# A change to a kernel

A Trainium2 kernel in raw Bass. Each change is traced through the code before it is run; then its result is given, and at the end why.

## The inputs

From the reference program:

~~~python
D_MODEL = 2048
BATCH = 1
SEQ = 256
DEPTH = 2
N_META = 16
GRID_W = 64
EPS = 1e-6
NA_HEADS = 8
NA_DIM = 128
NA_WIDTH = NA_HEADS * NA_DIM
WIN_H = 8
WIN_W = 16
NA_QB = 16
NA_KSPAN = NA_QB + WIN_W
ML_HEADS = 4
ML_QK = 128
ML_V = 256
ML_QK_WIDTH = ML_HEADS * ML_QK
ML_WIDTH = ML_HEADS * ML_V
ML_CHUNK = 64
MIX_WIDTH = NA_WIDTH + ML_WIDTH
EVEN_SIZES = (NA_WIDTH, NA_WIDTH, NA_WIDTH, ML_QK_WIDTH, ML_QK_WIDTH, ML_WIDTH, ML_WIDTH, 4 * ML_HEADS)
EVEN_IN = 3 * NA_WIDTH + 2 * ML_QK_WIDTH + 2 * ML_WIDTH + 4 * ML_HEADS
GLA_HEADS = 4
GLA_DK = 256
GLA_DV = 512
GLA_KW = GLA_HEADS * GLA_DK
GLA_VW = GLA_HEADS * GLA_DV
GLA_RANK = 16
GLA_TAU = 16.0
GLA_CHUNK = 64
ODD_SIZES = (GLA_KW, GLA_KW, GLA_VW, GLA_VW, GLA_RANK, GLA_RANK)
ODD_IN = 2 * GLA_KW + 2 * GLA_VW + 2 * GLA_RANK
D_FF = 5632
CONV_W = 3
N_EVEN = (DEPTH + 1) // 2
N_ODD = DEPTH // 2
kernel_name = 'hybrid_natten_mlstm_gla_encoder'
_drawn_inputs = setup_inputs
def setup_inputs(seed: int = 0) -> dict:
    key = jax.random.key(seed)
    ks = jax.random.split(key, 24)
    nrm = lambda kk, shape, scale: jax.random.normal(kk, shape, jnp.float32) * scale
    gain = lambda kk, shape: 1.0 + nrm(kk, shape, 0.02)
    f_bias = jnp.linspace(3.0, 6.0, ML_HEADS, dtype=jnp.float32)
    zeros_h = jnp.zeros((ML_HEADS,), jnp.float32)
    gate_offset = jnp.concatenate([zeros_h, f_bias, zeros_h, f_bias])
    return {
        'x': nrm(ks[0], (BATCH, SEQ, D_MODEL), 1.0),
        'meta_tokens': nrm(ks[1], (N_META, D_MODEL), 1.0),
        'norm_mix': gain(ks[2], (DEPTH, D_MODEL)),
        'norm_ffn': gain(ks[3], (DEPTH, D_MODEL)),
        'ab_w_in': nrm(ks[4], (N_EVEN, D_MODEL, EVEN_IN), D_MODEL ** -0.5),
        'ab_gate_bias': nrm(ks[5], (N_EVEN, 4 * ML_HEADS), 0.01) + gate_offset,
        'ab_q_gain': gain(ks[6], (N_EVEN, NA_DIM)),
        'ab_k_gain': gain(ks[7], (N_EVEN, NA_DIM)),
        'ab_rel_bias': nrm(ks[8], (N_EVEN, NA_HEADS, 2 * WIN_H - 1, 2 * WIN_W - 1), 0.02),
        'ab_ml_gain': gain(ks[9], (N_EVEN, ML_WIDTH)),
        'ab_w_out': nrm(ks[10], (N_EVEN, MIX_WIDTH, D_MODEL), MIX_WIDTH ** -0.5),
        'c_w_in': nrm(ks[11], (N_ODD, D_MODEL, ODD_IN), D_MODEL ** -0.5),
        'c_gate_up': nrm(ks[12], (N_ODD, 2, GLA_RANK, GLA_KW), GLA_RANK ** -0.5),
        'c_gate_bias': nrm(ks[13], (N_ODD, 2, GLA_KW), 0.1),
        'c_head_gain': gain(ks[14], (N_ODD, GLA_VW)),
        'c_w_out': nrm(ks[15], (N_ODD, GLA_VW, D_MODEL), GLA_VW ** -0.5),
        'ffn_w_up': nrm(ks[16], (DEPTH, D_MODEL, 2 * D_FF), D_MODEL ** -0.5),
        'ffn_conv_w': nrm(ks[17], (DEPTH, CONV_W, 2 * D_FF), CONV_W ** -0.5),
        'ffn_conv_b': nrm(ks[18], (DEPTH, 2 * D_FF), 0.01),
        'ffn_w_down': nrm(ks[19], (DEPTH, D_FF, D_MODEL), D_FF ** -0.5),
    }
def setup_inputs(seed=0):
    import zlib
    import numpy as np
    out = dict(_drawn_inputs(seed))
    spreads = {}
    factors = {'ab_q_gain': 8.0,
     'ab_k_gain': 8.0,
     'ab_rel_bias': 49.058,
     'ab_ml_gain': 5.2,
     'c_gate_bias': 2.868,
     'c_head_gain': 19.691,
     'ffn_conv_b': 5.145,
     'norm_ffn': 4.345}
    for name, (base, spread) in spreads.items():
        noise = np.random.default_rng([zlib.crc32(name.encode()), seed]).standard_normal(out[name].shape)
        drawn = base * np.exp(spread * noise) if base else spread * noise
        out[name] = __import__('jax').numpy.asarray(drawn.astype(out[name].dtype))
    for name, factor in factors.items():
        out[name] = (out[name] * factor).astype(out[name].dtype)
    return out
~~~

## The kernel

This version passes the check below. Parts that the changes do not touch are left out, as marked.

~~~python
import numpy as np
import concourse.bass as bass
from concourse import mybir
from contextlib import ExitStack
F32 = mybir.dt.float32
F32R = mybir.dt.float32r
BF16 = mybir.dt.bfloat16
U16 = mybir.dt.uint16
ALU = mybir.AluOpType
ACT = mybir.ActivationFunctionType
AX = mybir.AxisListType
P = 128
D = 2048
KT = D // P
SEQ, META = 256, 16
# ... lines 16 to 55 left out
def build(nc, x, meta_tokens, norm_mix, norm_ffn, ab_w_in, ab_gate_bias, ab_q_gain, ab_k_gain,
# ... lines 57 to 93 left out
    for g, before in zip(gemms[1:], gemms):
# ... lines 95 to 99 left out
    with ctx:
# ... lines 101 to 114 left out
        ident = sb("ident", [P, P])
# ... lines 116 to 125 left out
        ntmp = sb("ntmp", [P, 4, T])
        rstd = sb("rstd", [P, T])
        zone = place["at"]
        TB = T * 4
        GE = 48 * T + 3 * D
        proj_all = sb("proj_all", [P, GE + 8 * T], at=zone)
        proj = proj_all[:, 0:48 * T].rearrange("p (k t) -> p k t", t=T)
        v_tok = sb("v_tok", [P, 3, D], at=zone + 48 * TB)
        M = zone + 48 * TB + 3 * D * 4
# ... lines 135 to 144 left out
        vm_ml = sb("vm_ml", [META, 2, P], at=zone + 4 * TB)
# ... lines 146 to 167 left out
        vm_na = sb("vm_na", [META, 2, P], at=M + 12 * TB)
# ... lines 169 to 181 left out
        v_r = sb("v_r", [P, D], F32R, at=zone + 48 * TB)
        vm = sb("vm", [META, 2, P], at=lmask_at + 7 * P * 2)
# ... lines 184 to 208 left out
        pm = [ps[:, 4 + b, :] for b in range(4)]
        names = {}
        def S(name):
            if name not in names:
                names[name] = ctx.enter_context(nc.semaphore(name))
            return names[name]
        landed = [S(f"weights_landed{j}") for j in range(4)]
        all_sems = """const_done ones_done half_in hi_half split_half meta_done meta_hi meta_ready ssq_ready ssq_spread gain_in param_in conv_in tail_in c_tail_in meta_in gup_in hi_done split_done used bank_free u_ready conv_mid gates_done
            silu_done mid_done mid_split act_chain dve_chain pool_chain xT_done h_dve h_act par_done par_evac
            sq_ready sq_added ss_ready rt_ready rs_ready x_hi act_ready n_ready tail_high tail_split tail_done tail_evac
            vt_done vt_copied qk_sq qk_ss qk_rt qk_ready rq_rt bias_ready
            na_scores na_biased na_max na_exp na_norm na_ptdone na_ptcopied na_pv na_stored mask_done tail_added
            last_used last_added out_last sel_copied row_high row_split gup_high gup_split tail_rhigh tail_rsplit v_low ml_ptlow na_ptlow gl_ah gl_al
            nm_scores nm_max nm_exp nm_norm nm_ptdone nm_ptcopied
            pads ml_forget ml_input ml_c ml_cbk ml_ln ml_nm ml_en ml_cols ml_colc ml_cb ml_scores ml_x_done ml_w_done ml_pn ml_used
            ml_ptdone ml_ptcopied ml_pv ml_stored ml_normed ml_made po_sq po_sum po_ss po_rt po_gate
            gu_mm gu_x gu_neg gu_ln gu_min b_done gl_kc gl_km gl_up gl_g gl_cp gl_pv gl_stored
            lmask_done qv_mask_done out_done out_evac out_sent sel_done""".split()
        for n in all_sems:
            S(n)
        def bcast(ap, n, at=1):
            dims = [list(v) for v in ap.ap]
            dims.insert(at, [0, n])
            return bass.AP(ap.tensor, ap.offset, dims)
        def parted(ap):
            dims = [list(v) for v in ap.ap]
            step, n = dims.pop()
            return bass.AP(ap.tensor, ap.offset, dims + [[step, 2], [2 * step, n // 2]])
        def strided(ap, dims):
            return bass.AP(ap.tensor, ap.offset, [list(ap.ap[0])] + dims)
        HEAD_AT = [0, 11, 24, 35]
        order = sorted((HEAD_AT[hd] + 2 * i, hd, i) for hd in range(GLA_HEADS) for i in range(1 + NL))
        units = [(hd, i) for _, hd, i in order]
        UNIT_AT = {t: u for u, (t, _, _) in enumerate(order)}
        steps = [(hd, i) for hd, i in units if i < NL]
        merges = [(hd, i) for hd, i in units if 2 <= i <= 7]
        def level_span(l):
            kind, H = LEVELS[l]
            if kind == "in":
                return (0, T) if H <= 8 else (META, T)
            return (0, META + P) if H == META else (0, T)
        def half_of(ap, l, right):
            H = LEVELS[l][1]
            t0, t1 = level_span(l)
            v = ap[:, :, t0:t1].rearrange("p a (g b) -> p a g b", b=2 * H)
            return v[:, :, :, H:2 * H] if right else v[:, :, :, 0:H]
        def total_of(ap, l, right):
            H = LEVELS[l][1]
            t0, t1 = level_span(l)
            v = ap[:, :, t0:t1].rearrange("p a (g b) -> p a g b", b=2 * H)
            r = 2 * H - 1 if right else H - 1
            v = v[:, :, :, r:r + 1]
            dims = [list(d) for d in v.ap]
            dims[-1] = [0, H]
            return bass.AP(v.tensor, v.offset, dims)
        def left_of(hd, side):
            b = 2 * hd if side == "q" else 8 + 2 * hd
            return proj[:, b:b + 2, :]
        def right_of(hd, side):
            return gl_e[:, hd % 2, 0 if side == "q" else 1, :, :]
        def merged(hd, i):
            return kc[:, merges.index((hd, i)) % 2, :, :] if (hd, i) in merges else left_of(hd, "k")
        def woven(hd, j, t0, n, H):
            x0 = (2 * hd + j) * T + t0
            y0 = GE + ((hd % 2) * 4 + j) * T + t0
            dims = [[GE + 8 * T, P], [2 * H, n // (2 * H)], [y0 - x0 + H, 2]]
            return bass.AP(proj_all, x0, dims if H == 1 else dims + [[1, H]])
        EDGE = T
        def o_tile(n):
            hd, e = n // 4, n % 4
            return proj[:, (2 * hd + e) if e < 2 else (8 + 2 * hd + e - 2), :]
        E_ML, E_NA = list(range(32, 40)), list(range(16, 24))
        GL_TICKS = 80
        GL_VT = {4 * (k + 1): (2 * k, 2 * k + 1) for k in range(8)}
        WEIGH = {21: 0, 22: 1, 23: 2, 25: 3, 33: 4, 34: 5, 35: 6, 36: 7, 45: 8, 46: 9, 47: 10, 48: 11,
                 56: 12, 57: 13, 58: 14, 59: 15}
        AT_SPLIT = {a + 2 * NL + 2: hd for hd, a in enumerate(HEAD_AT)}
        SQUARE = {26: 0, 37: 1, 49: 2, 60: 3}
        SUMMED = {t + 1: hd for t, hd in SQUARE.items()}
        SILU = {42: 0, 48: 1, 56: 2, 64: 3}
        MAKE = {t0 + k: n0 + k for t0, n0 in ((44, 0), (50, 4), (57, 8), (65, 12)) for k in range(4)}
        HIGH = {61: range(0, 4), 62: range(4, 8), 66: (8, 9), 67: (10, 11), 69: (12, 13), 70: (14, 15)}
        def before(t, table):
            return sum((len(v) if isinstance(v, tuple) else 1) for q, v in table.items() if q < t)
        NORM_V = [V_MIX, V_FFN, V_MIX + KT, V_FFN + KT]
        NORM_READY = [0, 32, 48, 80]
        NORM_EARLY = [0, 8, 12, 8]
        SOON = (1, 3)
        LATE, SOON_LATE = {6: 0, 7: 1}, {5: 0, 7: 1}
        PAIR_BANK = [4 if p % 3 == 0 else 6 if p % 3 == 1 else 2 for p in range(KT // 2)]
        FETCH_AFTER = {2: 1, 4: 2, 6: 3}
        TURN_AFTER = {0: (2,), 1: (3, 4), 2: (5,), 3: (6,), 4: (7,)}
        meta_ps = ps[:, 1, 0:2 * P].rearrange("p (j t k) -> p k j t", j=2, t=META)
        NORM_BEFORE = [None, "na_out", "down02", "gl_out1"]
        VT_COL = [1024 + P * n for n in range(8)] + [P * n for n in range(8)] + [P * n for n in range(16)]
        EVEN_TICKS = 104
        ROW_LO = 32
        EVEN_VT = {17: ((0, 0), (1, 1)), 18: ((2, 0), (3, 1)), 28: ((4, 1),), 29: ((5, 1),), 30: ((6, 1),), 31: ((7, 1),),
                   78: ((8, 0), (9, 1)), 87: ((10, 3),), 88: ((11, 3),), 89: ((12, 3),), 95: ((13, 3),), 97: ((14, 3),), 99: ((15, 3),)}
        CB0 = 10
        MIX0, UNIT, PER_HEAD = 15, 3, 9
        WEIGH0 = MIX0 + 11
        SIGMOID = {42: 0, 43: 1, 44: 2, 45: 3}
        GATED = {46: 0, 48: 1, 50: 2, 58: 3}
        QK_AT = {t: k for k, t in enumerate((61, 62, 65, 66, 69, 70, 73, 74))}
        BIAS0 = 70
        QK_FIRST = 61
        RQ0, META0 = 76, 78
        NA_AT = {t: n for n, t in enumerate((79, 80, 81, 82, 83, 87, 88, 89, 90, 92, 93, 94, 95, 96, 97, 98))}
        WEIGH_AT = {t + 4: n // 2 for t, n in NA_AT.items() if n % 2}
        NA_HIGH = {88: 0, 89: 1, 92: 2, 94: 3, 97: 4, 99: 5, 101: 6, 103: 7}
        Y_SPLIT = {85: range(0, 4), 86: range(4, 8)}
        OUT_PARTS = [(b, 512 * q, 512) for q in range(3) for b in range(2)] + [(b, c0, 256) for c0 in (1536, 1792) for b in range(2)]
        def at_tick(t, start, every, count):
            n = (t - start) // every
            return n if (t - start) % every == 0 and 0 <= n < count else None
        def cb(hd, d):
            k = 2 * hd + d
            return v_tok[:, k // 3, (k % 3) * T:(k % 3 + 1) * T]
        def closing(g, i, grp):
            return g["name"] == "down12" and isinstance(i, int) and i == g["iters"] - 1 and grp == 1
        def advance(side):
            next(side, None)
        def finish(side):
            for _ in side:
                pass
        block = ctx.enter_context(nc.Block())
        @block.sync
        def _(sp):
            def fetch(g, i, s, wait=True):
# ... lines 339 to 348 left out
                src = bass.AP(g["w"].tensor, g["w"].offset + row * n + off + i * step,
                              [[n, P], [n * P, kc], [1, 256]])
                dst = raw[:, s % 4, 0:kc * 256].rearrange("p (k c) -> p k c", k=kc)
                sp.dma_start(dst, src).then_inc(landed[s % 4], 16)
            def fetch_half(b):
                g = gemms[0]
                n = g["w"].shape[1]
                src = bass.AP(g["w"].tensor, g["w"].offset + 2 * b * P * n + g["col0"], [[n, P], [n * P, 2], [1, 256]])
                dst = raw[:, 0, 512 * b:512 * (b + 1)].rearrange("p (k c) -> p k c", k=2)
                sp.dma_start(dst, src).then_inc(landed[0] if b else S("half_in"), 16)
# ... lines 359 to 386 left out
        def _(pool):
            chain = Chain(pool, S("pool_chain"))
            g_ = nc.gpsimd
            chain.link(g_.memset(ident[:, :], 0.0))
            g_.affine_select(out=ident[:, :], in_=ident[:, :], compare_op=ALU.not_equal, fill=1.0, base=0,
# ... lines 392 to 394 left out
            g_.memset(v_r[:, 1024:2048].bitcast(F32), 0.0).then_inc(S("pads"), 1)
# ... lines 396 to 411 left out
            def v_low(n, v):
                pool.wait_ge(S("vt_copied"), n + 1)
                c = VT_COL[n]
                g_.tensor_tensor(v_r[32:32 + META, c:c + P], v[:, n % 2, :], v_r[0:META, c:c + P].bitcast(F32),
                                 ALU.subtract).then_inc(S("v_low"), 1)
                pool.wait_ge(S("v_low"), n + 1)
            for t in range(QK_FIRST):
                for n, _ in EVEN_VT.get(t - 1, ()):
                    v_low(n, vm_ml)
# ... lines 421 to 432 left out
            g_.memset(v_r[:, 0:1024].bitcast(F32), 0.0)
# ... lines 434 to 453 left out
            for t in range(META0, EVEN_TICKS):
                for n, _ in EVEN_VT.get(t - 1, ()):
                    v_low(n, vm_na)
# ... lines 457 to 469 left out
            g_.memset(v_r[:, :].bitcast(F32), 0.0).then_inc(S("pads"), 1)
# ... lines 471 to 486 left out
            g_.tensor_scalar(qv_mask[:, 2:4], ident[0:META, META - 2:META], 2.0, None, ALU.mult)
            g_.tensor_copy(qv_mask[:, 4:5], ident[0:META, META - 1:META])
            g_.tensor_copy(qv_mask[:, 5:6], ident[0:META, META - 2:META - 1]).then_inc(S("qv_mask_done"), 1)
            for t in range(GL_TICKS):
                for n in GL_VT.get(t - 1, ()):
                    v_low(16 + n, vm)
# ... lines 493 to 498 left out
                if t not in SQUARE:
                    continue
                hd = SQUARE[t]
# ... lines 502 to 506 left out
        def _(act):
# ... lines 508 to 636 left out
                if n in (1, 3):
                    A(eps[:, 3:4], eps[:, 0:1], ACT.Silu)
                yield
                if n in (0, 2):
                    w = GATES if n == 0 else LRS
                    act.wait_ge(S("tail_done"), n // 2 + 1)
                    A(tail_t[0:w, :], pm[1][LRS:LRS + w, 0:T], ACT.Copy).then_inc(S("tail_added"), 1)
                if n == 2:
                    act.wait_ge(S("tail_evac"), 2)
                    A(tail_r[:, :], tail[:, :], ACT.Copy).then_inc(S("tail_rhigh"), 1)
                    act.wait_ge(S("tail_rhigh"), 1)
                    A(tail_r[LRS:2 * LRS, :], tail[0:LRS, :], ACT.Copy).then_inc(S("tail_rhigh"), 1)
                    yield
                if n == 0:
                    yield
                    act.wait_ge(S("par_done"), 2)
                    flat = conv[:, :, :, :].rearrange("p a b c -> p (a b c)")
                    A(flat[:, 0:440], pm[2][:, 0:440], ACT.Copy)
                    A(flat[:, 440:704], pm[3][:, 0:264], ACT.Copy)
                    A(vec[:, V_FFN:V_N], pm[3][:, 264 + V_FFN:264 + V_N], ACT.Copy).then_inc(S("par_evac"), 1)
                    yield
            def vt_copy(n, b):
                act.wait_ge(S("vt_done"), n + 1)
                if n in (0, 8, 16):
                    act.wait_ge(S("pads"), {0: 1, 8: 4, 16: 5}[n])
                c = VT_COL[n]
                if n >= 2:
                    act.wait_ge(S("v_low"), n - 1)
                A(v_r[0:META, c:c + P], pm[b][0:META, 2 * P:3 * P], ACT.Copy)
                A(v_r[64:64 + META, c:c + P], pm[b][0:META, 2 * P:3 * P], ACT.Copy)
                A((vm_ml if n < 8 else vm_na if n < 16 else vm)[:, n % 2, :], pm[b][0:META, 2 * P:3 * P], ACT.Copy)
                A(v_tok[:, 1:3, c:c + P], strided(pm[b], [[P, 2], [1, P]]), ACT.Copy).then_inc(S("vt_copied"), 1)
            def load_bias(n):
                hd, qt = n // 2, n % 2
                if n >= 4:
                    act.wait_ge(S("na_biased"), n - 3)
                for rr in range(2):
                    r = 2 * qt + 1 - rr
                    dst = bias[64 * rr:64 * rr + 64, n % 4, META:T].rearrange("p (r c) -> p r c", r=ROWS)
                    off = ab_rel_bias.offset + hd * 15 * 31 + (WIN_H - 1 - r) * 31 + (WIN_W - 1) - (GRID_W - 1)
                    act.dma_start(dst, bass.AP(ab_rel_bias.tensor, off, [[1, GRID_W], [31, ROWS], [1, GRID_W]])).then_inc(S(f"bias_in{n % 4}"), 16)
            def even():
                M_ = ML_HEADS
                for t in range(EVEN_TICKS):
                    for n, b in EVEN_VT.get(t - 1, ()):
                        vt_copy(n, b)
                    if t == 1:
                        act.wait_ge(S("tail_evac"), 1)
                        act.wait_ge(S("pads"), 2)
                        for j in (1, 3, 0, 2):
                            dst = row_f[:, j // 2, :] if j % 2 else row_c[0:M_, j // 2, :]
                            act.dma_start(dst, tail[4 * j:4 * j + 4, :]).then_inc(S("ml_forget" if j % 2 else "ml_input"), 16)
                    if t == 2:
                        act.wait_ge(S("ml_forget"), 32)
                        chain.link(A(row_l[:, :, :], row_f[:, :, :], ACT.Abs))
                        chain.link(A(row_l[:, :, :], row_l[:, :, :], ACT.Exp, scale=-1.0))
                    if t == 3:
                        A(row_l[:, :, :], row_l[:, :, :], ACT.Ln, bias=1.0).then_inc(S("ml_ln"), 1)
                    if t == 4:
                        act.wait_ge(S("sel_done"), 1)
                        A(sel_r[:, :, :], selrow[:, :, :], ACT.Copy).then_inc(S("sel_copied"), 1)
                    if t == 6:
                        act.wait_ge(S("ml_c"), 1)
                        A(row_r[:, :, :], row_c[:, :, :], ACT.Copy).then_inc(S("row_high"), 1)
                    if t == 7:
                        act.wait_ge(S("ml_nm"), 1)
                        A(row_f[:, :, :], row_l[:, :, :], ACT.Exp).then_inc(S("ml_en"), 1)
                    if t == 9:
                        act.wait_ge(S("ml_cols"), 1)
                        A(cols[:, 1:3, :, :, :].rearrange("p a b c d -> p (a b c d)"), pm[0][:, 16:48], ACT.Copy)
                        A(cols[0:META, 0, :, :, :].rearrange("p b c d -> p (b c d)"), pm[0][0:META, 0:16],
                          ACT.Copy).then_inc(S("ml_colc"), 1)
                    hd = at_tick(t, CB0 + 1, 1, M_)
                    if hd is not None:
                        act.wait_ge(S("ml_cb"), hd + 1)
                        for d in range(2):
                            ins = A(cb(hd, d), pm[d][:, 0:T], ACT.Copy)
                        ins.then_inc(S("ml_cbk"), 1)
                    u = at_tick(t, MIX0 + 4, UNIT, 3 * M_)
                    if u is not None:
                        t0, tn = TILES[u % 3]
                        act.wait_ge(S("ml_ptdone"), u + 1)
                        if u % 3 == 0 and u:
                            act.wait_ge(S("ml_pv"), u // 3)
                        if u == 0:
                            act.wait_ge(S("pads"), 3)
                        if u % 3 == 0 and u:
                            act.wait_ge(S("ml_ptlow"), u // 3)
                        A(ml_ptr[0:META, t0:t0 + tn], pm[3][0:META, 2 * P:2 * P + tn], ACT.Copy)
                        A(ml_ptr[32:32 + META, t0:t0 + tn], pm[3][0:META, 2 * P:2 * P + tn], ACT.Copy)
                        A(ml_raw[:, t0:t0 + tn], pm[3][0:META, 2 * P:2 * P + tn], ACT.Copy)
                        A(ml_ptt[:, :, t0:t0 + tn], strided(pm[3], [[P, 2], [1, tn]]), ACT.Copy).then_inc(S("ml_ptcopied"), 1)
                    hd = at_tick(t, WEIGH0 + 1, PER_HEAD, M_)
                    if hd is not None:
                        act.wait_ge(S("ml_pv"), hd + 1)
# ... lines 732 to 742 left out
                    if t in SIGMOID:
                        hd = SIGMOID[t]
                        act.wait_ge(S("bank_free"), 2 + G["na_in"]["gr0"])
                        o_ = proj[:, 40 + 2 * hd:42 + 2 * hd, :]
# ... lines 747 to 758 left out
                    if t in QK_AT:
# ... lines 760 to 766 left out
                        q_ = back(proj[:, k, META:T])
                        A(back(q_rev[:, k, :])[:, :, ::-1], q_, ACT.Copy)
                        A(back(sq2[:, k % 2, 0, META:T])[:, :, ::-1], q_, ACT.Square)
                        A(sq2[:, k % 2, 0, 0:META], proj[:, k, 0:META], ACT.Square)
                        A(sq2[:, k % 2, 1, :], proj[:, 8 + k, :], ACT.Square).then_inc(S("qk_sq"), 1)
# ... lines 772 to 803 left out
                    if t - 1 in WEIGH_AT:
# ... lines 805 to 808 left out
                        A(ntmp[:, hd % 4, :], pm[3][:, 0:T], ACT.Copy).then_inc(S("na_stored"), 1)
                    if t in NA_HIGH:
# ... lines 811 to 814 left out
                        A(act_hi[:, 8 + hd, :, :], parted(ntmp[:, hd % 4, :]), ACT.Copy).then_inc(S("x_hi"), 1)
# ... lines 816 to 904 left out
            def gla():
                act.wait_ge(S("bank_free"), 2 + G["v_in"]["gr0"])
                for t in range(GL_TICKS):
                    for n in GL_VT.get(t - 1, ()):
                        vt_copy(16 + n, 2 + n % 2)
                    if t - 1 in WEIGH:
                        n = WEIGH[t - 1]
# ... lines 912 to 922 left out
                    if t in SILU:
                        hd = SILU[t]
                        act.wait_ge(S("bank_free"), 2 + G["v_in"]["gr0"] + 8 + 2 * (hd + 1))
                        g4 = proj[:, 32 + 4 * hd:36 + 4 * hd, Q0:T]
                        A(g4, g4, ACT.Silu).then_inc(S("po_gate"), 1)
                    if t in SQUARE:
                        hd = SQUARE[t]
                        act.wait_ge(S("gl_stored"), 4 * hd + 4)
                        for j in range(2):
                            b = 2 * hd if j == 0 else 8 + 2 * hd
                            ins = A(bc[:, j, 2 * hd:2 * hd + 2, Q0:T], proj[:, b:b + 2, Q0:T], ACT.Square, scale=GLA_SCALE)
# ... lines 934 to 939 left out
                    if t in HEAD_AT:
                        hd = HEAD_AT.index(t)
# ... lines 942 to 953 left out
                    for k in HIGH.get(t, ()):
# ... lines 955 to 992 left out
        def _(dve):
# ... lines 994 to 1008 left out
            def evac(g, i, grp, part=None):
# ... lines 1010 to 1032 left out
                if g["evac"] == "v":
# ... lines 1034 to 1036 left out
                    V.tensor_tensor(ntmp[:, 2 * (gi % 2):2 * (gi % 2) + 2, :], banks, rs, ALU.mult).then_inc(S("bank_free"), 1)
                    return
                if g["evac"] == "store":
                    o = proj[:, bass.ds(i * 4 + (g["p0"] + 2 * grp), 2), t0:T]
# ... lines 1041 to 1082 left out
            def gemm(g, first=None, beside=None, last_beside=None, late=LATE):
# ... lines 1084 to 1111 left out
                else:
                    n0 = chain.n
# ... lines 1114 to 1116 left out
                    assert chain.n - n0 == per, (chain.n - n0, per)
# ... lines 1118 to 1146 left out
            def spread_squares():
                dve.wait_ge(S("ssq_ready"), 3)
                r = sq[:, 0, :]
                V.tensor_reduce(r[:, 0:META], ident[:, :].rearrange("p (t k) -> p t k", t=META), AX.X, ALU.add)
                V.tensor_scalar(r[:, META:META + P], ident[:, :], ssq[:, 0:1], None, ALU.mult)
                link(V.tensor_scalar(r[:, META + P:T], ident[:, :], ssq[:, 1:2], None, ALU.mult))
# ... lines 1153 to 1225 left out
            def normed_k(u):
                dve.wait_ge(S("qk_rt"), u + 1)
                link(V.reciprocal(rt2[:, u % 2, :], rt2[:, u % 2, :]))
                V.scalar_tensor_tensor(proj[:, 8 + u, :], proj[:, 8 + u, :], vec[:, V_KG:V_KG + 1], rt2[:, u % 2, :],
# ... lines 1230 to 1245 left out
                if n >= 2:
                    dve.wait_ge(S("na_exp"), n - 1)
                V.scalar_tensor_tensor(na_s[:, n % 2, :], pm[n % 2][:, 0:T], col[:, 32 + n:33 + n], bias[:, n % 4, :],
                                       ALU.mult, ALU.add).then_inc(S("na_biased"), 1)
                dve.wait_ge(S("na_biased"), n + 1)
                V.tensor_reduce(col[:, n % 2:n % 2 + 1], na_s[:, n % 2, :], AX.X, ALU.max, negate=True).then_inc(S("na_max"), 1)
            def soft_b(n):
                dve.wait_ge(S("na_exp"), n + 1)
                c = col[:, 4 + n % 2:5 + n % 2]
                link(V.reciprocal(c, col[:, 2 + n % 2:3 + n % 2]))
                V.tensor_scalar(na_p[:, n % 2, :], na_p[:, n % 2, :], c, None, ALU.mult).then_inc(S("na_norm"), 1)
            def low(hd):
                dve.wait_ge(S("x_hi"), 24 + hd + 1)
                V.tensor_tensor(act_lo[:, 8 + hd, :, :], parted(ntmp[:, hd % 4, :]), act_hi[:, 8 + hd, :, :].bitcast(F32),
                                ALU.subtract).then_inc(S("act_ready"), 1)
            def even():
                one = bass.AP(ones, 0, [[P, ML_HEADS], [0, T]])
                for t in range(EVEN_TICKS):
                    if t == 4:
                        dve.wait_ge(S("ml_ln"), 1)
                        dve.wait_ge(S("ml_forget"), 32)
                        dve.wait_ge(S("ml_input"), 32)
                        link(V.scalar_tensor_tensor(row_l[:, :, :], row_f[:, :, :], 0.0, row_l[:, :, :], ALU.min, ALU.subtract))
                        V.tensor_tensor_scan(turn(row_b, 0), one, turn(row_l, 0), 0.0, ALU.mult, ALU.add)
                        link(V.tensor_tensor_scan(turn(row_b, 1), one, turn(row_l, 1), 0.0, ALU.mult, ALU.add))
                        V.tensor_tensor(row_c[0:ML_HEADS, :, :], row_c[0:ML_HEADS, :, :], row_b[:, :, :], ALU.subtract).then_inc(S("ml_c"), 1)
                        dve.wait_ge(S("ml_c"), 1)
                    if t == 5:
                        V.tensor_tensor_scan(turn(row_m, 0), one, turn(row_c[0:ML_HEADS, :, :], 0), 0.0, ALU.mult, ALU.max)
                        link(V.tensor_tensor_scan(turn(row_m, 1), one, turn(row_c[0:ML_HEADS, :, :], 1), 0.0, ALU.mult, ALU.max))
                        link(V.scalar_tensor_tensor(row_l[:, :, :], row_b[:, :, :], -1.0, row_m[:, :, :], ALU.mult, ALU.subtract))
                        V.tensor_scalar(row_m[:, :, :], row_m[:, :, :], -1.0, None, ALU.mult).then_inc(S("ml_nm"), 1)
                    if t == 7:
                        dve.wait_ge(S("row_high"), 1)
                        V.tensor_tensor(row_r[ROW_LO:ROW_LO + ML_HEADS, :, :], row_c[0:ML_HEADS, :, :],
                                        row_r[0:ML_HEADS, :, :].bitcast(F32), ALU.subtract).then_inc(S("row_split"), 1)
                    if t == MIX0:
                        dve.wait_ge(S("ml_colc"), 1)
                        dve.wait_ge(S("mask_done"), 2)
                    u = at_tick(t, MIX0 + 2, UNIT, 3 * ML_HEADS)
                    if u is not None:
                        mix_p(u)
                    u = at_tick(t, MIX0, UNIT, 3 * ML_HEADS)
                    if u is not None:
                        mix_x(u)
                    hd = at_tick(t, WEIGH0 + 4, PER_HEAD, ML_HEADS)
                    if hd is not None:
                        dve.wait_ge(S("po_rt"), hd + 1)
                        link(V.reciprocal(e_rr[:, :], e_rr[:, :]))
                        for k in (2 * hd, 2 * hd + 1):
                            ins = V.scalar_tensor_tensor(y_ml[:, k, :], y_ml[:, k, :], vec[:, V_ML + k:V_ML + k + 1], e_rr[:, :],
                                                         ALU.mult, ALU.mult)
                        ins.then_inc(S("ml_normed"), 1)
                    if t in GATED:
                        hd = GATED[t]
                        dve.wait_ge(S("ml_normed"), hd + 1)
                        dve.wait_ge(S("po_gate"), hd + 1)
                        for k in (2 * hd, 2 * hd + 1):
                            V.tensor_tensor(y_ml[:, k, :], y_ml[:, k, :], proj[:, 40 + k, :], ALU.mult).then_inc(S("ml_made"), 1)
# ... lines 1305 to 1346 left out
            def gates_side():
                dve.wait_ge(S("act_ready"), NORM_READY[2] + KT)
                V.memset(proj[:, 0:8, 0:Q0], 0.0)
                V.memset(gup[:, :, :], 0.0).then_inc(S("gup_in"), 1)
                yield from norm_side(2)
            def gla():
# ... lines 1353 to 1417 left out
                def take(u):
# ... lines 1419 to 1425 left out
                    if l is None:
                        if hd >= 2:
                            dve.wait_ge(S("gl_pv"), 4 * (hd - 1))
                        ins = V.scalar_tensor_tensor(diag, strided(b, [[P, 2], [1, P]]), 2.0, bcast(ident[:, :], 2),
# ... lines 1430 to 1448 left out
                for t in range(GL_TICKS):
# ... lines 1450 to 1454 left out
                    if t in MAKE:
                        make(MAKE[t])
                    for k in HIGH.get(t, ()):
                        low_gla(k)
                    yield
            def make(k):
# ... lines 1461 to 1467 left out
                V.tensor_tensor(o, o, proj[:, 32 + k, Q0:T], ALU.mult).then_inc(S("n_ready"), 1)
# ... lines 1469 to 1539 left out
        def _(pe):
            mm = nc.tensor.matmul
            tr = nc.tensor.transpose
# ... lines 1543 to 1608 left out
            def turn_in(p):
# ... lines 1610 to 1615 left out
                for k in (2 * p, 2 * p + 1):
                    for b in range(2):
                        ins = tr(ps[:, PAIR_BANK[p] + k % 2, b * P:(b + 1) * P], tok[:, b, k * P:(k + 1) * P], ident[:, :])
# ... lines 1619 to 1622 left out
            def turn_meta():
                pe.wait_ge(S("meta_in"), 16)
                for j in range(2):
                    ins = tr(ps[:, 1, j * P:(j + 1) * P], tok_m[:, j, :], ident[:, :])
                ins.then_inc(S("meta_done"), 1)
            def norm_side(n):
# ... lines 1629 to 1631 left out
                    pe.wait_ge(S("h_dve"), 4)
                    pe.wait_ge(S("h_act"), 4)
                    pe.wait_ge(S("ssq_spread"), 1)
                else:
                    pe.wait_ge(S("sq_added"), 5 * n)
                mm(pm[0][:, 0:T], ones[:, :], sq[:, 0, :], start=True, stop=True).then_inc(S("ss_ready"), 1)
                yield
                if n in (0, 2):
                    w = GATES if n == 0 else LRS
                    pe.wait_ge(S("tail_split"), n // 2 + 1)
                    for k in range(KT):
                        xh, xl = (x_[:, k, :, :].rearrange("p a b -> p b a") for x_ in (act_hi, act_lo))
                        if k:
                            mm(pm[1][0:w, 0:T], tail_st[:, k, 0:w], xl, start=False, stop=False)
                        ins = mm(pm[1][0:LRS + w, 0:T], tail_st[:, k, 0:LRS + w], xh, start=(k == 0), stop=(k == KT - 1))
                        if k == 0:
                            mm(pm[1][0:w, 0:T], tail_st[:, k, 0:w], xl, start=False, stop=False)
                    ins.then_inc(S("tail_done"), 1)
                    yield
                if n == 0:
                    pe.wait_ge(S("conv_in"), 16 * 8)
                    for j in range(8):
                        b = pm[2] if j < 5 else pm[3]
                        ins = tr(b[:, 88 * (j % 5):88 * (j % 5 + 1)], stage[0:88, j, :], ident[0:88, 0:88])
                    pe.wait_ge(S("param_in"), 16 * 6)
                    ins = tr(pm[3][:, 264:264 + V_N], stage[0:V_N, 8, :], ident[0:V_N, 0:V_N])
                    ins.then_inc(S("par_done"), 1)
                    yield
            def vt(n, src, b):
                tr(pm[b][0:META, 2 * P:3 * P], src[:, 0:META], ident[:, :])
                tr(pm[b][:, 0:P], src[:, META:META + P], ident[:, :])
                tr(pm[b][:, P:2 * P], src[:, META + P:T], ident[:, :]).then_inc(S("vt_done"), 1)
            def weigh(o, v0, ptt, ptm, low):
                mm(o, v_tok[:, 1, v0:v0 + P], ptt[:, 0, :], start=True, stop=False)
                mm(o, v_tok[:, 2, v0:v0 + P], ptt[:, 1, :], start=False, stop=False)
                for name, n in low:
                    pe.wait_ge(S(name), n)
                return mm(o, v_r[:, v0:v0 + P], ptm, start=False, stop=True)
            def even():
                gr = G["na_in"]["gr0"]
                for t in range(EVEN_TICKS):
                    if t == 0:
                        pe.wait_ge(S("par_evac"), 2)
                    if t == 8:
                        pe.wait_ge(S("ml_nm"), 1)
                        pe.wait_ge(S("ml_en"), 1)
                        for tt, (t0, tn) in enumerate(TILES):
                            for d in range(2):
                                for q, row in enumerate((row_m, row_f)):
                                    o = ((tt * 2 + d) * 2 + q) * 4
                                    ins = mm(pm[0][0:tn, o:o + 4], row[:, d, t0:t0 + tn], ident[0:4, 0:4], start=True, stop=True)
                        ins.then_inc(S("ml_cols"), 1)
                    hd = at_tick(t, CB0, 1, ML_HEADS)
                    if hd is not None:
                        if hd == 0:
                            pe.wait_ge(S("sel_copied"), 1)
                            pe.wait_ge(S("row_split"), 1)
                            pe.wait_ge(S("ml_colc"), 1)
                        else:
                            pe.wait_ge(S("ml_cbk"), hd)
                        for d in range(2):
                            ins = mm(pm[d][:, 0:T], sel_r[:, hd, :], row_r[:, d, :], start=True, stop=True)
                        ins.then_inc(S("ml_cb"), 1)
                    u = at_tick(t, MIX0, UNIT, 3 * ML_HEADS)
                    if u is not None:
                        hd, (t0, tn) = u // 3, TILES[u % 3]
                        if u == 0:
                            pe.wait_ge(S("bank_free"), 2 + 4)
                            pe.wait_ge(S("ml_ln"), 1)
                        else:
                            pe.wait_ge(S("ml_used"), u)
                        mm(pm[2][:, 0:T], proj[:, 24 + hd, t0:t0 + P], proj[:, 28 + hd, :], start=True, stop=True).then_inc(S("ml_scores"), 1)
# ... lines 1704 to 1716 left out
                    if u is not None:
# ... lines 1718 to 1722 left out
                        tr(b[0:META, 2 * P:2 * P + tn], ml_sum[0:tn, 0:META], ident[0:tn, 0:tn])
                        tr(b[:, 0:tn], ml_sum[0:tn, META:META + P], ident[0:tn, 0:tn])
                        tr(b[:, P:P + tn], ml_sum[0:tn, META + P:T], ident[0:tn, 0:tn]).then_inc(S("ml_ptdone"), 1)
# ... lines 1726 to 1732 left out
                        if k:
                            pe.wait_ge(S("qk_rt"), k)
                        else:
                            pe.wait_ge(S("ml_ptcopied"), 3 * ML_HEADS)
                        mm(pm[2][:, 0:T], ones[:, :], sq2[:, k % 2, 1, :], start=True, stop=True)
                        for tt, (t0, tn) in enumerate(TILES):
                            x_ = sq2[:, k % 2, 0, t0:t0 + P]
                            c = k if tt == 0 else 8 + 2 * k + tt - 1
                            ins = mm(pm[3][:, c:c + 1], x_, ones[:, 0:1], start=True, stop=True)
                        ins.then_inc(S("qk_ss"), 1)
                    for n, b in EVEN_VT.get(t, ()):
                        if n < 8:
                            pe.wait_ge(S("bank_free"), 2 + 4 + n // 2 + 1)
                        else:
                            pe.wait_ge(S("bank_free"), 2 + gr + 8 + (n - 8) // 2 + 1)
                        if n < 2:
                            pe.wait_ge(S("ml_cbk"), ML_HEADS)
                        elif n < 4:
                            pe.wait_ge(S("vt_copied"), n - 1)
                        elif n < 8:
                            pe.wait_ge(S("ml_stored"), 1)
                            pe.wait_ge(S("vt_copied"), n)
                        elif n < 10:
                            pe.wait_ge(S("po_rt"), ML_HEADS)
                        else:
                            pe.wait_ge(S("na_stored"), sum(1 for q in WEIGH_AT if q < t))
                            pe.wait_ge(S("vt_copied"), n)
                        vt(n, proj[:, E_ML[n] if n < 8 else E_NA[n - 8], :], b)
                    if t == META0:
                        pe.wait_ge(S("qk_ready"), NA_HEADS)
                        pe.wait_ge(S("rq_rt"), 1)
                        for hd in range(NA_HEADS):
                            ins = mm(pm[3][0:META, META * hd:META * (hd + 1)], proj[:, hd, 0:META], proj[:, 8 + hd, 0:META], start=True, stop=True)
                        ins.then_inc(S("nm_scores"), 1)
                    if t == META0 + 2:
                        pe.wait_ge(S("nm_norm"), 1)
                        for hd in range(NA_HEADS):
                            ins = tr(pm[3][0:META, P + META * hd:P + META * (hd + 1)], na_m[:, hd, :], ident[0:META, 0:META])
                        ins.then_inc(S("nm_ptdone"), 1)
                    if t in NA_AT:
                        n = NA_AT[t]
                        hd, qt = n // 2, n % 2
                        t0 = TILES[1 + qt][0]
                        if n < 2:
                            pe.wait_ge(S("vt_copied"), 10)
                        else:
                            pe.wait_ge(S("na_biased"), n - 1)
                        mm(pm[n % 2][:, 0:T], q_rev[:, hd, t0 - META:t0 - META + P], proj[:, 8 + hd, :], start=True, stop=True).then_inc(S("na_scores"), 1)
                    if t - 3 in NA_AT:
                        n = NA_AT[t - 3]
                        pe.wait_ge(S("na_norm"), n + 1)
                        if n >= 1:
                            pe.wait_ge(S("na_ptcopied"), n)
                        b = pm[2]
                        tr(b[0:META, 2 * P:3 * P], na_p[:, n % 2, 0:META], ident[:, :])
                        tr(b[:, 0:P], na_p[:, n % 2, META:META + P], ident[:, :])
                        tr(b[:, P:2 * P], na_p[:, n % 2, META + P:T], ident[:, :]).then_inc(S("na_ptdone"), 1)
# ... lines 1790 to 1807 left out
                    for j in range(2):
                        for m in range(2):
                            c = (2 * p + m) * P
                            ins = mm(pm[2 * j + m][:, 0:T], gup_r[:, j, c:c + P], tail_r[:, :], start=True, stop=True)
                    ins.then_inc(S("gu_mm"), 1)
                    for t in range(6):
                        yield
            def gram(o, l0, ln, r0, rn, L, R):
                for j in range(2):
                    ins = mm(o, L[:, j, l0:l0 + ln], R[:, j, r0:r0 + rn], start=(j == 0), stop=(j == 1))
                return ins
            def gram_woven(o, hd, i, t0, n):
                L = merged(hd, i)
                for j in range(2):
                    ins = mm(o, L[:, j, t0:t0 + n], woven(hd, j, t0, n, LEVELS[i - 1][1]), start=(j == 0), stop=(j == 1))
                return ins
            def gla():
                pe.wait_ge(S("bank_free"), 2 + G["v_in"]["gr0"])
                pe.wait_ge(S("gu_x"), GLA_HEADS)
                for t in range(GL_TICKS):
                    if t in UNIT_AT:
                        unit(UNIT_AT[t])
                    if t in GL_VT or t in WEIGH or t in SUMMED:
                        pe.wait_ge(S("vt_copied"), 16 + before(t, GL_VT))
                        pe.wait_ge(S("gl_stored"), before(t, WEIGH))
                        pe.wait_ge(S("po_rt"), ML_HEADS + before(t, SUMMED))
                    for n in GL_VT.get(t, ()):
                        pe.wait_ge(S("bank_free"), 2 + G["v_in"]["gr0"] + n // 2 + 1)
                        vt(16 + n, ntmp[:, n % 4, :], 2 + n % 2)
                    if t in WEIGH:
                        n = WEIGH[t]
                        hd = n // 4
                        pe.wait_ge(S("gl_cp"), units.index((hd, NL)) + 1)
                        o, v0 = pm[2 + n % 2][:, Q0:T], n * P
                        weigh(o, v0, at_t[:, hd % 2, :, Q0:T], at_r[:, Q0:T],
                              (("gl_al", hd + 1), ("v_low", 16 + n + 1))).then_inc(S("gl_pv"), 1)
                    if t in SUMMED:
                        squares(SUMMED[t])
                    yield
            def squares(hd):
                pe.wait_ge(S("po_sum"), 4 + hd + 1)
                mm(pm[2 + hd % 2][:, Q0:T], ones[:, :], bc[:, 0, 2 * hd, Q0:T], start=True, stop=True).then_inc(S("po_ss"), 1)
            def unit(u):
                hd, i = units[u]
                b = pm[u % 2]
                if u >= 2:
                    pe.wait_ge(S("gl_cp"), u - 1)
                if i == 0:
                    L, R = left_of(hd, "k"), left_of(hd, "q")
                    gram(b[:, 0:P], META, P, META, P, L, R)
                    gram(b[:, P:2 * P], META + P, P, META + P, P, L, R).then_inc(S("gl_g"), 1)
                    return
                pe.wait_ge(S("gl_up"), steps.index((hd, i - 1)) + 1)
                if (hd, i) in merges:
                    pe.wait_ge(S("gl_km"), merges.index((hd, i)) + 1)
                kind, H = LEVELS[i - 1]
                lk, lq, rk, rq = left_of(hd, "k"), left_of(hd, "q"), right_of(hd, "k"), right_of(hd, "q")
# ... lines 1865 to 1879 left out
            tr(ps[:, 2, 0:V_FFN], stage[0:V_FFN, 8, :], ident[0:V_FFN, 0:V_FFN]).then_inc(S("par_done"), 1)
# ... lines 1881 to 1909 left out
            def ending():
                for t in range(8 * 4):
                    if t == 29:
                        pe.wait_ge(S("bank_free"), 2 + G["down12"]["gr0"] + 7)
                        for b in range(2):
                            for j in range(2):
                                ins = tr(pm[2 + b][:, j * P:(j + 1) * P], h[:, 12 + j, TILES[1 + b][0]:TILES[1 + b][0] + P], ident[:, :])
                            ins.then_inc(S("out_done"), 1)
                    for b in range(2):
                        q = at_tick(t, 8 + 1 + 2 * b, 8, 3)
                        if q is not None:
# ... lines 1921 to 1924 left out
                            for j in range(4):
                                ins = tr(pm[n % 4][:, j * P:(j + 1) * P], h[:, 4 * q + j, t0:t0 + P], ident[:, :])
# ... lines 1927 to 1929 left out
                for j in range(2):
                    pe.wait_ge(S("last_added"), j + 1)
                    for b in range(2):
                        ins = tr(pm[b][:, j * P:(j + 1) * P], h[:, 14 + j, TILES[1 + b][0]:TILES[1 + b][0] + P], ident[:, :])
# ... lines 1934 to 1956 left out
~~~

## The check

Each version is built for the chip and then run in the instruction-level simulator with its race detector on. The run must end, and the outputs must be finite and agree with the reference within bounds. A version can fail by a data race, a semaphore race, a deadlock, NaN or inf, wrong values, a read of memory that it has not written, or a refusal by the build. The simulator fills memory that was never written with NaN and refuses most reads of bytes that still belong to an earlier tile.

## Change 1, to the kernel above

~~~diff
--- before.py
+++ after.py
@@ -300,6 +300,7 @@
         TURN_AFTER = {0: (2,), 1: (3, 4), 2: (5,), 3: (6,), 4: (7,)}
         meta_ps = ps[:, 1, 0:2 * P].rearrange("p (j t k) -> p k j t", j=2, t=META)
         NORM_BEFORE = [None, "na_out", "down02", "gl_out1"]
+        VT_META = [0, 0] + [1] * 6 + [0, 0] + [3] * 6 + [2] * 16
         VT_COL = [1024 + P * n for n in range(8)] + [P * n for n in range(8)] + [P * n for n in range(16)]
         EVEN_TICKS = 104
         ROW_LO = 32
@@ -662,9 +663,11 @@
                 c = VT_COL[n]
                 if n >= 2:
                     act.wait_ge(S("v_low"), n - 1)
-                A(v_r[0:META, c:c + P], pm[b][0:META, 2 * P:3 * P], ACT.Copy)
-                A(v_r[64:64 + META, c:c + P], pm[b][0:META, 2 * P:3 * P], ACT.Copy)
-                A((vm_ml if n < 8 else vm_na if n < 16 else vm)[:, n % 2, :], pm[b][0:META, 2 * P:3 * P], ACT.Copy)
+                r0 = 2 * META * (n % 2)
+                rows = pm[VT_META[n]][r0:r0 + META, 3 * P:4 * P]
+                A(v_r[0:META, c:c + P], rows, ACT.Copy)
+                A(v_r[64:64 + META, c:c + P], rows, ACT.Copy)
+                A((vm_ml if n < 8 else vm_na if n < 16 else vm)[:, n % 2, :], rows, ACT.Copy)
                 A(v_tok[:, 1:3, c:c + P], strided(pm[b], [[P, 2], [1, P]]), ACT.Copy).then_inc(S("vt_copied"), 1)
             def load_bias(n):
                 hd, qt = n // 2, n % 2
@@ -1657,8 +1660,10 @@
                     ins = tr(pm[3][:, 264:264 + V_N], stage[0:V_N, 8, :], ident[0:V_N, 0:V_N])
                     ins.then_inc(S("par_done"), 1)
                     yield
-            def vt(n, src, b):
-                tr(pm[b][0:META, 2 * P:3 * P], src[:, 0:META], ident[:, :])
+            def vt(n, tiles, k, b):
+                src = tiles[:, k, :]
+                if n % 2 == 0:
+                    tr(pm[VT_META[n]][0:4 * META, 3 * P:4 * P], tiles[:, k:k + 2, 0:2 * META], ident[:, :])
                 tr(pm[b][:, 0:P], src[:, META:META + P], ident[:, :])
                 tr(pm[b][:, P:2 * P], src[:, META + P:T], ident[:, :]).then_inc(S("vt_done"), 1)
             def weigh(o, v0, ptt, ptm, low):
@@ -1757,7 +1762,7 @@
                         else:
                             pe.wait_ge(S("na_stored"), sum(1 for q in WEIGH_AT if q < t))
                             pe.wait_ge(S("vt_copied"), n)
-                        vt(n, proj[:, E_ML[n] if n < 8 else E_NA[n - 8], :], b)
+                        vt(n, proj, E_ML[n] if n < 8 else E_NA[n - 8], b)
                     if t == META0:
                         pe.wait_ge(S("qk_ready"), NA_HEADS)
                         pe.wait_ge(S("rq_rt"), 1)
@@ -1833,7 +1838,7 @@
                         pe.wait_ge(S("po_rt"), ML_HEADS + before(t, SUMMED))
                     for n in GL_VT.get(t, ()):
                         pe.wait_ge(S("bank_free"), 2 + G["v_in"]["gr0"] + n // 2 + 1)
-                        vt(16 + n, ntmp[:, n % 4, :], 2 + n % 2)
+                        vt(16 + n, ntmp, n % 4, 2 + n % 2)
                     if t in WEIGH:
                         n = WEIGH[t]
                         hd = n // 4
~~~

### Trace

1. The diff, hunk by hunk.
 - A new table `VT_META = [0,0] + [1]*6 + [0,0] + [3]*6 + [2]*16` has 32 entries, naming the pm bank that holds the meta rows of transpose n.
 - `vt_copy` (ACT) reads its meta rows from `pm[VT_META[n]][r0:r0+META, 3P:4P]` with r0 = 32*(n%2), instead of `pm[b][0:META, 2P:3P]`. It still reads columns 0:256 of `pm[b]`.
 - `vt` (PE) takes the whole tile array and an index k. For even n it writes one transpose of `tiles[:, k:k+2, 0:32]` to `pm[VT_META[n]][0:64, 384:512]`. For odd n it writes no meta block.
 - The call in `even()` passes `proj` and E_ML/E_NA; the call in `gla()` passes `ntmp` and n % 4.

2. Shape and row map. The source is 128 partitions by 2 x 32 = 64 columns, so the output has 64 rows and 128 columns. Rows 0..31 hold tokens 0..31 of tile k, and rows 32..63 those of tile k+1. The meta tokens are the first 16 of each, so r0 = 0 for even n and 32 for odd n picks the right rows. Both starts are quadrant starts. Columns 384..511 of fp32 end exactly at the 2 KiB bank's end. PE writes PSUM and ACT reads it, which are legal roles.

3. Is tile k+1 the one that n+1 would use, and is it written by then? E_ML is 32..39 and E_NA is 16..23, both consecutive; for ntmp, even n gives k = 0 or 2 and k+1 = 1 or 3. The wait is `bank_free` at `2 + 4 + n//2 + 1` for n < 8, `2 + gr + 8 + (n-8)//2 + 1` for 8..15, and `... + n//2 + 1` in gla. n and n+1 have the same n//2, and `evac` writes `ntmp[:, 2*(gi%2):2*(gi%2)+2, :]` and proj tiles in pairs. Both tiles are ready. In gla the n+1 transpose is in the same tick, so ntmp has no new lifetime beyond its slot.

4. Data lifetime of meta rows between even and odd n. For n = 4 at tick 28 the rows lie in pm[1] until n = 5's copy at tick 30. The printed writers of pm[0..3] in that span touch columns 0:T (272), or pm[3] up to 384. A `start=True` clears bits and not data, by the Trainium skill's PSUM page. Columns 384:512 survive. For n = 10 and 11 the bank is pm[3]; the printed NA output evacuated by ACT is `pm[3][:, 0:T]`, so the columns survive there too.

5. Meta bank reuse for the first trips, with EVEN_VT 17: ((0,0),(1,1)) and 18: ((2,0),(3,1)).
 - PE tick 17: n = 0 writes pm[0] meta (rows of 0 and 1), then pm[0] 0:256, vt_done 1. n = 1 writes pm[1] 0:256, vt_done 2.
 - ACT tick 18: `vt_copy(0, 0)` reads pm[0], vt_copied 1. `vt_copy(1, 1)` reads meta three times from pm[0][32:48, 384:512], then pm[1][:, 0:256], vt_copied 2.
 - PE tick 18, n = 2: `elif n < 4: pe.wait_ge(S("vt_copied"), n - 1)`, which is vt_copied >= 1.

6. What does n = 2 write after that wait? VT_META[2] = 1, so its first instruction writes pm[1][0:64, 384:512]; the next ones write pm[0][:, 0:128] and pm[0][:, 128:256]. With vt_copied at 1, ACT is only starting `vt_copy(1, 1)`, which reads pm[0] for its meta rows and pm[1] for v_tok. In the old code n = 2 touched pm[0] only and `vt_copy(1)` touched pm[1] only, so count 1 sufficed. Now both banks are touched by both engines.

7. Do the bytes overlap? pm[1] columns 384:512 against 0:256, and pm[0] columns 0:256 against 384:512, are disjoint. The banks and quadrants are not: PE covers quadrants 0 and 1 of pm[1] while ACT reads all of them, and PE covers every quadrant of pm[0] while ACT reads quadrant 1. The Trainium skill, in its PSUM page, says a TensorE write and a ScalarE read in one bank and quadrant collide even at disjoint columns, and that software must guard by bank.

8. Does another printed wait order it? At tick 18 PE also meets u = 1, waiting on `ml_used` >= 1, which concerns the mixing of u = 0. The ACT copy of u = 0 comes at MIX0+4 = 19, after the vt copies of tick 18, so it is no earlier gate. `bank_free` at 2+4+2 is DVE's count. The lines of the mix (1704-1722) and of the GEMM between ticks are left out; the printed lines show no wait on ACT's second copy. n = 3 waits vt_copied >= 2, but it comes after n = 2.

9. Later trips. n = 4..7 wait `vt_copied` >= n, so everything earlier is copied before pm[1] is touched. n = 8 and 9 put meta in pm[0]: PE's n = 9 writes pm[1] while ACT copies n = 8 from pm[0], and the next scores in pm[0] wait for vt_copied 10. These are ordered.

10. n = 10..15 wait vt_copied >= n and na_stored, with b and VT_META both 3. In gla, all meta sits in pm[2]; at tick 4 n = 0 writes pm[2], n = 1 only pm[3], and every later VT, WEIGH or SUMMED tick waits `vt_copied` >= 16 + before(t, GL_VT). Ordered.

11. v_r rows and the vm buffers are written in the same order by the same ACT instructions, and Pool's v_low reads `v[:, n%2, :]` as before. `vt_copied` and `vt_done` still count one per n.

12. Weighing. Layout, readiness and values hold up. One open place is n = 2 at tick 18, whose count vt_copied >= 1 leaves ACT's copy of n = 1 unordered against PE writes in both pm[0] and pm[1]. The forecast is a PSUM bank conflict reported as a data race; the remaining doubt is whether an omitted GEMM wait orders the pair.

Verdict before the run: it fails with a data race (chance of passing: 14 in 100).

### Result

The version was refused by the build.

~~~text
AssertionError: matmul: the stationary operand (lhsT) lowers to [[21376, 128], [272, 2], [1, 32]], which must be a [K, M] pattern with exactly one free dimension (got 3 dims including the partition dim); slice or rearrange lhsT so its free dims merge (the compiler back end: "RHS AP can only have one free dimension")
  line 1598, in body: advance(side)
  line 332, in advance: next(side, None)
  line 1765, in even: vt(n, proj, E_ML[n] if n < 8 else E_NA[n - 8], b)
  line 1666, in vt: tr(pm[VT_META[n]][0:4 * META, 3 * P:4 * P], tiles[:, k:k + 2, 0:2 * META], ident[:, :])
~~~

## Why change 1 failed

Another version passed the same check. Against the failing version (the hunks that bear on the fault; 5 others are left out):

~~~diff
--- before.py
+++ after.py
@@ -300,13 +300,12 @@
         TURN_AFTER = {0: (2,), 1: (3, 4), 2: (5,), 3: (6,), 4: (7,)}
         meta_ps = ps[:, 1, 0:2 * P].rearrange("p (j t k) -> p k j t", j=2, t=META)
         NORM_BEFORE = [None, "na_out", "down02", "gl_out1"]
-        VT_META = [0, 0] + [1] * 6 + [0, 0] + [3] * 6 + [2] * 16
         VT_COL = [1024 + P * n for n in range(8)] + [P * n for n in range(8)] + [P * n for n in range(16)]
         EVEN_TICKS = 104
         ROW_LO = 32
         EVEN_VT = {17: ((0, 0), (1, 1)), 18: ((2, 0), (3, 1)), 28: ((4, 1),), 29: ((5, 1),), 30: ((6, 1),), 31: ((7, 1),),
                    78: ((8, 0), (9, 1)), 87: ((10, 3),), 88: ((11, 3),), 89: ((12, 3),), 95: ((13, 3),), 97: ((14, 3),), 99: ((15, 3),)}
-        CB0 = 10
+        CB0 = 11
         MIX0, UNIT, PER_HEAD = 15, 3, 9
         WEIGH0 = MIX0 + 11
         SIGMOID = {42: 0, 43: 1, 44: 2, 45: 3}
@@ -663,11 +662,9 @@
                 c = VT_COL[n]
                 if n >= 2:
                     act.wait_ge(S("v_low"), n - 1)
-                r0 = 2 * META * (n % 2)
-                rows = pm[VT_META[n]][r0:r0 + META, 3 * P:4 * P]
-                A(v_r[0:META, c:c + P], rows, ACT.Copy)
-                A(v_r[64:64 + META, c:c + P], rows, ACT.Copy)
-                A((vm_ml if n < 8 else vm_na if n < 16 else vm)[:, n % 2, :], rows, ACT.Copy)
+                A(v_r[0:META, c:c + P], pm[b][0:META, 2 * P:3 * P], ACT.Copy)
+                A(v_r[64:64 + META, c:c + P], pm[b][0:META, 2 * P:3 * P], ACT.Copy)
+                A((vm_ml if n < 8 else vm_na if n < 16 else vm)[:, n % 2, :], pm[b][0:META, 2 * P:3 * P], ACT.Copy)
                 A(v_tok[:, 1:3, c:c + P], strided(pm[b], [[P, 2], [1, P]]), ACT.Copy).then_inc(S("vt_copied"), 1)
             def load_bias(n):
                 hd, qt = n // 2, n % 2
@@ -1660,10 +1657,8 @@
                     ins = tr(pm[3][:, 264:264 + V_N], stage[0:V_N, 8, :], ident[0:V_N, 0:V_N])
                     ins.then_inc(S("par_done"), 1)
                     yield
-            def vt(n, tiles, k, b):
-                src = tiles[:, k, :]
-                if n % 2 == 0:
-                    tr(pm[VT_META[n]][0:4 * META, 3 * P:4 * P], tiles[:, k:k + 2, 0:2 * META], ident[:, :])
+            def vt(n, src, b):
+                tr(pm[b][0:META, 2 * P:3 * P], src[:, 0:META], ident[:, :])
                 tr(pm[b][:, 0:P], src[:, META:META + P], ident[:, :])
                 tr(pm[b][:, P:2 * P], src[:, META + P:T], ident[:, :]).then_inc(S("vt_done"), 1)
             def weigh(o, v0, ptt, ptm, low):
@@ -1762,7 +1757,7 @@
                         else:
                             pe.wait_ge(S("na_stored"), sum(1 for q in WEIGH_AT if q < t))
                             pe.wait_ge(S("vt_copied"), n)
-                        vt(n, proj, E_ML[n] if n < 8 else E_NA[n - 8], b)
+                        vt(n, proj[:, E_ML[n] if n < 8 else E_NA[n - 8], :], b)
                     if t == META0:
                         pe.wait_ge(S("qk_ready"), NA_HEADS)
                         pe.wait_ge(S("rq_rt"), 1)
@@ -1838,7 +1833,7 @@
                         pe.wait_ge(S("po_rt"), ML_HEADS + before(t, SUMMED))
                     for n in GL_VT.get(t, ()):
                         pe.wait_ge(S("bank_free"), 2 + G["v_in"]["gr0"] + n // 2 + 1)
-                        vt(16 + n, ntmp, n % 4, 2 + n % 2)
+                        vt(16 + n, ntmp[:, n % 4, :], 2 + n % 2)
                     if t in WEIGH:
                         n = WEIGH[t]
                         hd = n // 4
~~~

The first call of the new `vt` in `even()` is at tick 17 with n = 0 and k = `E_ML[0]` = 32. As n is even, it reaches `tr(pm[VT_META[n]][0:4 * META, 3 * P:4 * P], tiles[:, k:k + 2, 0:2 * META], ident[:, :])`. The message shows that `tr` lowers its data operand as the matmul's stationary operand, lhsT.

Its pattern is `[[21376, 128], [272, 2], [1, 32]]`. A partition's row of `proj_all` has 48 x 272 + 3 x 2048 + 8 x 272 = 21376 elements, the two tiles lie T = 272 apart, and each gives 32 contiguous elements. The two free dims would merge only if the outer step were 32.

The rule comes from the message: lhsT must have exactly one free dimension. It quotes the back end's words about the "RHS AP", while itself calling the operand lhsT.

The repair restores `tr(pm[b][0:META, 2 * P:3 * P], src[:, 0:META], ident[:, :])`, whose source is one run of 16 elements, and both calls pass one tile again. That removes the pattern itself. The same slice of `ntmp` in `gla()` had the same 272-apart form, and goes too. `VT_META` and the changed rows in `vt_copy` go with it.

On a chip. The build refuses this version, so no program exists and nothing reaches a chip.

The trace in hindsight. Step 2 went wrong. Step 12's "Layout, readiness and values hold up" repeats the fault of step 2. Step 2 counted "128 partitions by 2 x 32 = 64 columns" and closed on output rows, the bank's end and the engines' access to PSUM. It assumed that 64 elements in two runs serve as an operand just as 64 contiguous ones do, and never wrote the source out as steps and counts. `[272, 2], [1, 32]` was computable from `proj`'s rearrange and T = 272. The printed passing calls pass lhsT as single runs, such as `gup_r[:, j, c:c + P]`, while the many-dimensional patterns, `woven(...)` and the rearranged `xh` and `xl`, stand only as the moving operand. That contrast pointed at the operand's place, though the rule itself is not on the skill pages.

Steps 6 to 8 named a second fault: n = 2 writing pm[1] and pm[0] after only `vt_copied` >= 1. It is not run, since the build stopped first, and is likely by the skill's bank-and-quadrant rule. The passing version lacks it: n = 2 writes only pm[0], and `vt_copy(1, 1)` reads only pm[1].

To carry over. When a change widens a transpose or matmul source across several tiles, write the stationary operand as [step, count] pairs and check that its free dims merge into one, before looking at banks and waits.
